# A change to a kernel

A Trainium2 kernel in Tile. Each change is traced through the code before it is run; then its result is given, and at the end why.

## The inputs

From the reference program:

~~~python
D_MODEL = 1024
BATCH = 1
SEQ = 1024
DEPTH = 1
CTX_LEN = 256
GRID_W = 64
HEAD_DIM = 64
GQA_HEADS = 8
GQA_KV_HEADS = 2
GQA_GROUP = GQA_HEADS // GQA_KV_HEADS
DIFF_HEADS = 4
DIFF_V_DIM = 2 * HEAD_DIM
MIX_WIDTH = GQA_HEADS * HEAD_DIM + DIFF_HEADS * DIFF_V_DIM
A_Q_COLS = GQA_HEADS * HEAD_DIM
A_KV_COLS = GQA_KV_HEADS * HEAD_DIM
B_QK_COLS = DIFF_HEADS * 2 * HEAD_DIM
B_V_COLS = DIFF_HEADS * DIFF_V_DIM
QKV_COLS = A_Q_COLS + 2 * A_KV_COLS + 2 * B_QK_COLS + B_V_COLS
Q_BLOCK = 128
ROPE_THETA = 10000.0
N_EXPERTS = 32
TOP_K = 4
D_FF = D_MODEL
SWIGLU_ALPHA = 1.702
SWIGLU_LIMIT = 7.0
EXPERT_BLOCK = 128
N_MOD = 6
EPS = 1e-6
kernel_name = 'hybrid_gqa_diffattn_moe_dit_layer'
_drawn_inputs = setup_inputs
def setup_inputs(seed: int = 0) -> dict:
    key = jax.random.key(seed)
    ks = jax.random.split(key, 21)
    f32 = jnp.float32
    nrm = lambda k, shape, s: jax.random.normal(k, shape, f32) * s
    return {
        'x': nrm(ks[0], (BATCH, SEQ, D_MODEL), 1.0),
        'c': nrm(ks[1], (BATCH, D_MODEL), 1.0),
        'ctx': nrm(ks[2], (BATCH, CTX_LEN, D_MODEL), 1.0),
        'c_ctx': nrm(ks[3], (D_MODEL,), 1.0),
        'w_ada': nrm(ks[4], (DEPTH, D_MODEL, N_MOD * D_MODEL), 0.5 * D_MODEL ** -0.5),
        'b_ada': nrm(ks[5], (DEPTH, N_MOD * D_MODEL), 0.02),
        'g_attn': 1.0 + nrm(ks[6], (DEPTH, D_MODEL), 0.05),
        'w_qkv': nrm(ks[7], (DEPTH, D_MODEL, QKV_COLS), D_MODEL ** -0.5),
        'gqa_q_norm': 1.0 + nrm(ks[8], (DEPTH, HEAD_DIM), 0.05),
        'gqa_k_norm': 1.0 + nrm(ks[9], (DEPTH, HEAD_DIM), 0.05),
        'diff_lambda': nrm(ks[10], (DEPTH, 4, HEAD_DIM), 0.1),
        'diff_subln': 1.0 + nrm(ks[11], (DEPTH, DIFF_V_DIM), 0.05),
        'w_o': nrm(ks[12], (DEPTH, MIX_WIDTH, D_MODEL), MIX_WIDTH ** -0.5),
        'g_ffn': 1.0 + nrm(ks[13], (DEPTH, D_MODEL), 0.05),
        'w_router': nrm(ks[14], (DEPTH, D_MODEL, N_EXPERTS), D_MODEL ** -0.5),
        'b_router': nrm(ks[15], (DEPTH, N_EXPERTS), 0.01),
        'w_in': nrm(ks[16], (DEPTH, N_EXPERTS, D_MODEL, 2 * D_FF), D_MODEL ** -0.5),
        'b_in': nrm(ks[17], (DEPTH, N_EXPERTS, 2 * D_FF), 0.02),
        'w_out': nrm(ks[18], (DEPTH, N_EXPERTS, D_FF, D_MODEL), D_FF ** -0.5),
        'b_out': nrm(ks[19], (DEPTH, N_EXPERTS, D_MODEL), 0.02),
        'g_final': 1.0 + nrm(ks[20], (D_MODEL,), 0.05),
    }
def setup_inputs(seed=0):
    import zlib
    import numpy as np
    out = dict(_drawn_inputs(seed))
    spreads = {}
    factors = {'g_attn': 5.981,
     'gqa_q_norm': 8.0,
     'gqa_k_norm': 8.0,
     'diff_lambda': 3.655,
     'diff_subln': 3.831,
     'b_router': 21.079,
     'b_in': 23.407,
     'b_out': 29.661,
     'g_ffn': 3.292}
    for name, (base, spread) in spreads.items():
        noise = np.random.default_rng([zlib.crc32(name.encode()), seed]).standard_normal(out[name].shape)
        drawn = base * np.exp(spread * noise) if base else spread * noise
        out[name] = __import__('jax').numpy.asarray(drawn.astype(out[name].dtype))
    for name, factor in factors.items():
        out[name] = (out[name] * factor).astype(out[name].dtype)
    return out
~~~

## The kernel

This version passes the check below. Parts that the changes do not touch are left out, as marked.

~~~python
import math
from contextlib import ExitStack
import concourse.bass as bass
import concourse.tile as tile
from concourse import mybir
from concourse.bass import ds
from concourse._compat import with_exitstack
F32 = mybir.dt.float32
F32R = mybir.dt.float32r
BF = mybir.dt.bfloat16
I32 = mybir.dt.int32
U32 = mybir.dt.uint32
AF = mybir.ActivationFunctionType
OP = mybir.AluOpType
AX = mybir.AxisListType
PSUM = bass.MemoryType.PSUM
DRAM = bass.MemoryType.DRAM
D = 1024
# ... lines 19 to 35 left out
class K:
    def __init__(self, ctx, tc, I, out, dbg):
        self.ctx, self.tc, self.nc, self.I, self.out, self.dbg = ctx, tc, tc.nc, I, out, dbg
    def pool(self, name, bufs=1, space=None, ctx=None):
        kw = {"space": space} if space is not None else {}
        return (ctx or self.ctx).enter_context(self.tc.tile_pool(name=name, bufs=bufs, **kw))
    def rsqrt(self, ss, n, scale, tag, eng=None, eps=EPS):
        v, p = eng or self.nc.vector, self.small
        m = p.tile([128, n], F32, name="rs_m", tag=f"{tag}m", bufs=2)
        v.tensor_scalar(m, ss, scale, eps, op0=OP.mult, op1=OP.add)
        y = p.tile([128, n], F32, name="rs_y", tag=f"{tag}y", bufs=2)
        t = p.tile([128, n], F32, name="rs_t", tag=f"{tag}t", bufs=2)
        v.tensor_scalar(y.bitcast(I32), m.bitcast(I32), -0.5, float(0x5F3759DF), op0=OP.mult, op1=OP.add)
        v.tensor_scalar(m, m, -0.5, None, op0=OP.mult)
        for _ in range(3):
# ... lines 51 to 55 left out
            if v is self.nc.gpsimd:
                v.tensor_scalar(t, t, 1.5, None, op0=OP.add)
                v.tensor_tensor(y, y, t, op=OP.mult)
            else:
                v.scalar_tensor_tensor(y, t, 1.5, y, op0=OP.add, op1=OP.mult)
# ... lines 61 to 70 left out
        nc, I = self.nc, self.I
# ... lines 72 to 89 left out
    def stage_a(self):
        nc, I, tc = self.nc, self.I, self.tc
        with ExitStack() as ctx:
            sp = self.pool("a1", ctx=ctx)
            ps = self.pool("aps", space=PSUM, ctx=ctx)
            cols = sp.tile([32, 128], F32, name="cols")
            for i, n in enumerate(("c", "c_ctx", "g_attn")):
# ... lines 97 to 110 left out
            pc = ps.tile([128, 512], F32, name="g", tag="g", bufs=3)
# ... lines 112 to 127 left out
            def to_cols(t):
                with self.ahead('cols'):
                    pt = ps.tile([128, 8, 128], F32, name="t2", tag="t2", bufs=2)
# ... lines 131 to 149 left out
            def ada_steps(b):
                p = ps.tile([128, 512], F32, name="ga", tag="ga", bufs=1)
# ... lines 152 to 155 left out
                def step(k):
# ... lines 157 to 163 left out
                    if k == 6:
                        ba.append(bias_rows(b))
# ... lines 166 to 169 left out
            for k in range(8):
                A0[k]()
                if k in (4, 6, 7):
                    t = (4, 6, 7).index(k)
# ... lines 174 to 178 left out
            def wload(ci, ks):
                with self.ahead(('w', ci)):
                    kind, c0, n, _ = chunks[ci]
                    res = []
                    for k in ks:
# ... lines 184 to 190 left out
                        res.append((wh[:, :n], wl[:, :n]))
# ... lines 192 to 196 left out
            p = ps.tile([128, 4, 128], F32, name="g", tag="g", bufs=3)
            for i in range(4):
                nc.tensor.transpose(p[:, i, :], modr[0][:, 128 * i:128 * i + 128], self.ident)
            A = sp.tile([128, 2, 2, 4], F32, name="A")
            B = sp.tile([128, 2, 2, 4], F32, name="B")
            gcol = cc[:, 16:24].rearrange("p (a b) -> p a b", a=2)
            for s in range(2):
                for j in range(2):
                    nc.vector.tensor_copy(B[:, s, j, :], p[:, :, 32 * j + s])
                    nc.vector.scalar_tensor_tensor(A[:, s, j, :], p[:, :, 32 * (j + 2) + s], 1.0, gcol[:, j, :],
                                                   op0=OP.add, op1=OP.mult)
            A = A.rearrange("p s j i -> p s (j i)")
            B = B.rearrange("p s j i -> p s (j i)")
            hh, hl = {}, {}
            def modulate(t):
                with self.ahead('mod'):
                    s = 0 if t < 8 else 1
                    for k in range(8):
                        if k in (0,2,4,5,7,):
                            nc.vector.tensor_scalar(xT[t][:, k, :], xT[t][:, k, :], A[:, s, k:k + 1],
                                                    B[:, s, k:k + 1], op0=OP.mult, op1=OP.add)
                        else:
                            nc.scalar.activation(xT[t][:, k, :], xT[t][:, k, :], AF.Identity, bias=B[:, s, k:k + 1],
                                                 scale=A[:, s, k:k + 1])
# ... lines 221 to 228 left out
            for i, n in enumerate(("gqa_q_norm", "gqa_k_norm")):
                nc.sync.dma_start(gb[:, i, :], bcast_row(I[n], 0, 64))
            gt = {}
            for i, n in enumerate(("q", "k")):
# ... lines 233 to 258 left out
            def rms_heads(src, nh):
# ... lines 260 to 262 left out
                nc.vector.tensor_reduce(r[:, :nh], s2[:, :nh * 64].rearrange("p (h d) -> p h d", d=64),
                                        axis=AX.X, op=OP.add)
                return self.rsqrt(r[:, :nh], nh, 1.0 / 64, f"rh{nh}")
            def bank():
                return ps.tile([128, 8, 128], F32, name="t2", tag="t2", bufs=2)
# ... lines 268 to 271 left out
            def finish(kind, t, p):
                with self.ahead(('fin', kind)):
# ... lines 274 to 281 left out
                    elif kind == "kava":
# ... lines 283 to 296 left out
                        later.append((step + 3, prep))
# ... lines 298 to 303 left out
                    elif kind == "qa":
# ... lines 305 to 308 left out
                        if t == 0:
# ... lines 310 to 313 left out
                            later.append((step + 3, prep))
                        else:
                            store(self.qd[t * 128:t * 128 + 128, :512], o)
            def gemm(ci, t, W):
                n = chunks[ci][2]
                p = ps.tile([128, 512], F32, name="g", tag="g", bufs=3)
# ... lines 320 to 325 left out
            def ada_sum(b, h, k):
# ... lines 327 to 330 left out
                else:
                    nc.vector.scalar_tensor_tensor(sums[b, h], w, sT[:, k, 0:1], sums[b, h], op0=OP.mult, op1=OP.add)
            def ada_row(b, h):
                if h == 0:
                    mp[b] = ps.tile([128, 512], F32, name="ga", tag="ga", bufs=1)
# ... lines 336 to 340 left out
            for b in (1, 2):
                for h in range(2):
                    for k in range(8):
                        extra.append(lambda b=b, h=h, k=k: ada_sum(b, h, k))
# ... lines 345 to 349 left out
            for ci, (kind, _, _, tiles) in enumerate(chunks):
                nxt = []
                for i, t in enumerate(tiles):
# ... lines 353 to 363 left out
                    while later and later[0][0] <= step:
                        later.pop(0)[1]()
                    if kind in ("qb", "vb"):
                        for _ in range(2):
                            if extra:
                                extra.pop(0)()
                                if len(extra) % 8 == 0:
                                    n = 3 - len(extra) // 8
                                    later.append((step + 1, lambda n=n: ada_row(1 + n // 2, n % 2)))
# ... lines 373 to 380 left out
            for _, f in later:
# ... lines 382 to 414 left out
    def stage_c(self):
        nc, I, tc = self.nc, self.I, self.tc
        with ExitStack() as ctx:
            sp = self.pool("c1", ctx=ctx)
            ps = self.pool("cps", space=PSUM, ctx=ctx)
# ... lines 420 to 422 left out
            def bank():
                return ps.tile([128, 4, 128], F32, name="T", tag="T", bufs=2)
# ... lines 425 to 440 left out
            dl = self.gt2[:, :256].rearrange("p (a d) -> p a d", a=4)
# ... lines 442 to 445 left out
            def scores(Q, kS, pairs):
                M = ps.tile([128, 2, 256], F32, name="SM", tag="SM", bufs=1)
                S = [ps.tile([128, 1024], F32, name=f"S{i}", tag=f"S{i}", bufs=1) for i in range(2)]
# ... lines 449 to 457 left out
            def smax(MS):
                M, S = MS
                mm = self.small.tile([128, 2], F32, name="mm", tag="mm", bufs=3)
                ms = [self.small.tile([128, 1], F32, name="m", tag="m", bufs=6) for _ in range(2)]
# ... lines 462 to 467 left out
            def expo(MS, i, m, l2=None):
                M, S = MS
                P = sp.tile([128, NKEY], F32, name="P", tag="P", bufs=4)
                add = l2 is None
                if add:
# ... lines 473 to 478 left out
                if not add:
                    return P
                nc.vector.tensor_tensor(l, l2[:, 0:1], l2[:, 1:2], op=OP.add)
                return P, l
            def qsteps(t):
                qs = sp.tile([128, 8, 2, 64], F32, name="qs", tag="qs", bufs=1)
                Qs[t] = sp.tile([128, 2, 8, 128], F32R, name="Q", tag="Q", bufs=2)
                f = self.qprep(qs, bank, Qs[t], qr.pop(t))
# ... lines 487 to 489 left out
            def ksteps(t):
                ks = sp.tile([128, 8, 2, 64], F32, name="ks", tag="ks", bufs=1)
                f = self.kprep(ks, bank, kSb, kbr.pop(t), 8, t * 128)
# ... lines 493 to 497 left out
            def probs(u, MS):
# ... lines 499 to 501 left out
                if u < 32:
                    l2 = sp.tile([128, 2, 2], F32, name="l4", tag="l4", bufs=4)
                    with self.ahead(('e0', True)):
                        A = expo(MS, 0, m[0], l2[:, 0, :])
                    with self.ahead(('e1', True)):
                        B = expo(MS, 1, m[1], l2[:, 1, :])
                        ls = sp.tile([128, 2], F32, name="ls", tag="ls", bufs=4)
                        nc.vector.tensor_tensor(ls, l2[:, :, 0], l2[:, :, 1], op=OP.add)
# ... lines 510 to 512 left out
                    SS[u] = (A, B)
                    return
                with self.ahead(('e0', False)):
                    A, lA = expo(MS, 0, m[0])
# ... lines 517 to 522 left out
                nc.vector.scalar_tensor_tensor(A[:, :640], B[:, :640], r, A[:, :640], op0=OP.mult, op1=OP.add)
                nc.vector.scalar_tensor_tensor(A[:, 640:], B[:, 640:], r, A[:, 640:], op0=OP.mult, op1=OP.add)
                SS[u] = (A,)
# ... lines 526 to 528 left out
            for u in range(U + 2):
                t, i = divmod(u, 4)
                tw, pw = [], []
                if 0 <= u - 2 < U:
                    t2, i2 = divmod(u - 2, 4)
                    pv = ps.tile([128, 2, 128], F32, name="pv", tag="pv", bufs=1)
# ... lines 535 to 552 left out
                def tp(g):
                    w = tw[4 * g:4 * g + 4]
                    if w:
                        p = bank()
                        for k, (P, j) in enumerate(w):
                            nc.tensor.transpose(p[:, k, :], P[:, 128 * j:128 * j + 128], self.ident)
                        nc.scalar.activation(PT[u - 1][:, 4 * g:4 * g + len(w), :], p[:, :len(w)], AF.Copy)
                if u < 34:
# ... lines 561 to 565 left out
                    if n:
                        fill.pop(0)()
                    for k in range(5):
                        with self.ahead(('sc', True)):
                            seg[k]()
                        fill.pop(0)()
# ... lines 572 to 607 left out
                if u == 0:
# ... lines 609 to 612 left out
                    nc.vector.tensor_reduce(l2, d4[:, :, 0, :], axis=AX.X, op=OP.add)
# ... lines 614 to 632 left out
        nc, I = self.nc, self.I
# ... lines 634 to 640 left out
    def norm(self, ot, sso, ml):
# ... lines 642 to 646 left out
        nc.gpsimd.tensor_tensor(e2, sso, e2, op=OP.add)
# ... lines 648 to 658 left out
    def stage_d(self):
        nc, I, tc = self.nc, self.I, self.tc
        with ExitStack() as ctx:
            sp = self.pool("d1", ctx=ctx)
            ps = self.pool("dps2", space=PSUM, ctx=ctx)
            gf = sp.tile([128, D], F32, name="gf", tag="xr", bufs=2)
            nc.sync.dma_start(gf, bcast_row(I["g_ffn"], 0, D))
            for j in range(2):
                self.wo.append(self.rt.tile([128, 2, D], F32, name="woc", tag="rout", bufs=2))
# ... lines 668 to 679 left out
            for k in range(8):
# ... lines 681 to 683 left out
                wo.append((wh, wl))
            nc.vector.scalar_tensor_tensor(a2, a2, 1.0, gf, op0=OP.add, op1=OP.mult)
# ... lines 686 to 722 left out
            def shift_logits():
# ... lines 724 to 726 left out
                p = ps.tile([128, 512], F32, name="lg", tag="lg", bufs=2)
# ... lines 728 to 733 left out
            def part_a(t):
# ... lines 735 to 742 left out
                p = ps.tile([128, 2, 512], F32, name="pj", tag="pj", bufs=2)
                parts = [slice(0, D)] if t < NT - 1 else [slice(0, 512), slice(512, D)]
                pf = p.rearrange("p a b -> p (a b)")
                for k, h in [(k, h) for k in range(8) for h in range(2)] if t < NT - 1 else \
                        [(k, h) for h in range(2) for k in range(8)]:
                    wh, wl = wo[k]
                    c = slice(512 * h, 512 * h + 512)
                    self.mm3(p[:, h, :], mh[:, k, :], ml[:, k, :], wh[:, c], wl[:, c], k == 0, k == 7)
                sums = []
                for c in parts:
                    nc.vector.tensor_mul(x1[:, c], pf[:, c], gt1[:, c])
                    nc.vector.tensor_add(x1[:, c], x1[:, c], xr[:, c])
                    sums.append(sp.tile([128, 1], F32, name="s2", tag="s2", bufs=4))
# ... lines 756 to 772 left out
            def main_lists(M4, pos, rec):
# ... lines 774 to 778 left out
                nc.vector.tensor_scalar(val[:, :, 0], d, -1.0, float(-SEQ), op0=OP.mult, op1=OP.add)
# ... lines 780 to 782 left out
                p = ps.tile([128, 512], F32, name="lg", tag="lg", bufs=2)
# ... lines 784 to 786 left out
                def group(c):
# ... lines 788 to 791 left out
                    nc.vector.tensor_copy((self.im, self.gm)[c], p[:, 32 * c:32 * c + 32])
# ... lines 793 to 797 left out
                late.append(group)
# ... lines 799 to 801 left out
            def part_b(t):
                h2, rs = H2.pop(t)
                pt = ps.tile([128, 8, 128], F32, name="pt", tag="pt", bufs=1)
# ... lines 805 to 808 left out
                pl = ps.tile([128, 512], F32, name="lg", tag="lg", bufs=2)
# ... lines 810 to 814 left out
                else:
                    nc.vector.scalar_tensor_tensor(lg, pl[:, :32], rs, cb, op0=OP.mult, op1=OP.add)
# ... lines 817 to 835 left out
                with nc.allow_low_precision("sum of one-hots: exact"):
                    nc.vector.tensor_reduce(Ms, M4.rearrange("p k e -> p e k"), axis=AX.X, op=OP.add)
                pr = ps.tile([128, 512], F32, name="lg", tag="lg", bufs=2)
# ... lines 839 to 843 left out
                nc.vector.tensor_reduce(pos, Mp, axis=AX.X, op=OP.add)
# ... lines 845 to 847 left out
                nc.vector.scalar_tensor_tensor(idx, ixf, float(SLOTS), pos, op0=OP.mult, op1=OP.add)
                nc.vector.tensor_add(cum, cum, Ms)
                for k in range(4):
# ... lines 851 to 857 left out
                    scat.append(i)
            for t in range(NT):
# ... lines 860 to 862 left out
                if t == NT - 1:
                    early.append(early_lists())
                    for k in range(2, 2 + 4):
                        w = self.ri.tile([128, 2048], F32, name="rin", tag="rin", bufs=8)
                        nc.sync.dma_start(w, rows(I["w_in"], k * 128 * 2048, 128, 2048))
                        self.first.append(w)
                if t == 3:
                    shift_logits()
                if t == 2:
                    p = ps.tile([128, 8, 128], F32, name="pt", tag="pt", bufs=1)
# ... lines 873 to 876 left out
                if t == 5:
                    self.first = []
                    for k in range(2):
                        w = self.rt.tile([128, 2 * D], F32, name="rin0", tag="rout", bufs=2)
                        nc.sync.dma_start(w, rows(I["w_in"], k * 128 * 2048, 128, 2048))
                        self.first.append(w)
            ctx.enter_context(tc.manual_schedule())
            part_b(NT - 1)
            pc = ps.tile([128, 512], F32, name="lg", tag="lg", bufs=2)
# ... lines 886 to 892 left out
            nc.vector.tensor_reduce(nb[:, 0:1], gtm, axis=AX.X, op=OP.add)
# ... lines 894 to 905 left out
            nc.vector.tensor_scalar(ob[:, 32:64], ob[:, 32:64], 128.0, 192.0, op0=OP.mult, op1=OP.add)
            nc.vector.tensor_scalar(ob[:, 0:32], ob[:, 0:32], 31.0, None, op0=OP.min)
            nc.vector.scalar_tensor_tensor(ob[:, 0:32], ob[:, 0:32], float(SLOTS), ob[:, 32:64], op0=OP.mult, op1=OP.add)
            nc.vector.tensor_scalar(self.orow, ob[:, 0:32], float(32 * SLOTS - 128), None, op0=OP.min)
            nc.vector.tensor_copy(self.on, ob[:, 64:65])
            late[0](1)
    def biases(self, sp):
        nc, I = self.nc, self.I
        self.mod_row(self.gt2, 5)
        for h in range(4):
            q = slice(32 * h, 32 * h + 32)
            nc.gpsimd.tensor_copy(self.gt2l[q, :], self.gt2[q, 256 * h:256 * h + 256])
        bi, bo = I["b_in"], I["b_out"]
        nc.vector.memset(self.selm.bitcast(F32), 0.0)
        for c in range(2):
            raw = sp.tile([128, 768], F32, name="braw", tag="x1", bufs=2)
            for h in range(2):
                nc.sync.dma_start(raw[32 * h:32 * h + 32, :], rows(bi, 768 * c, 32, 768, 2048))
                q = slice(64 + 32 * h, 96 + 32 * h)
                if c == 0:
                    nc.sync.dma_start(raw[q, :512], rows(bi, 1536, 32, 512, 2048))
                    nc.sync.dma_start(raw[q, 512:], rows(bo, 0, 32, 256, 1024))
                else:
                    nc.sync.dma_start(raw[q, :], rows(bo, 256, 32, 768, 1024))
            b = self.bias[:, 768 * c:768 * c + 768]
            nc.scalar.activation(b, raw, AF.Copy)
            for h in (1, 3):
                q = slice(32 * h, 32 * h + 32)
                nc.vector.tensor_sub(b[q, :], raw[q, :], b[q, :].bitcast(F32))
        for h in range(4):
            q = slice(32 * h, 32 * h + 32)
            nc.vector.tensor_copy(self.selm[q, h // 2, :], self.ident[q, q])
    def stage_e(self):
        nc, I, tc = self.nc, self.I, self.tc
        ep = self.ep
        win, wout = I["w_in"], I["w_out"]
        NE = 32
        with ExitStack() as ctx:
            sp = self.pool("e1", ctx=ctx)
            ps = self.pool("eps", space=PSUM, ctx=ctx)
            ctx.enter_context(tc.manual_schedule())
# ... lines 947 to 953 stand in the diff
                    return sp.tile([128, 2048], F32, name="rin", tag="rinx", bufs=1)
                return self.ri.tile([128, 2048], F32, name="rin", tag="rin", bufs=8)
            def load_in(e, ks=range(8), eng=nc.sync):
                RAW_IN.setdefault(e, list(self.first) if e == 0 else [])
                for k in ks:
                    w = rin()
                    eng.dma_start(w, rows(win, (e * 1024 + k * 128) * 2048, 128, 2048))
                    RAW_IN[e].append(w)
            def load_out(e, cs=range(4), eng=nc.sync):
                R = RAW_OUT.setdefault(e, [None] * 4)
                for c in cs:
                    if e == NE - 1:
                        w = rin()
                    else:
                        w = (self.rt if c < 2 else sp).tile([128, 2048], F32, name="rout", tag="rout", bufs=2)
                    eng.dma_start(w.rearrange("p (k n) -> p k n", k=2),
# ... lines 970 to 978 stand in the diff
                    nc.gpsimd.indirect_dma_start(
                        out=xg, out_offset=None, in_=self.h2d[:, :],
                        in_offset=bass.IndirectOffsetOnAxis(ap=self.im[:, e:e + 1], axis=0))
                XG[e] = [xg]
            def gather_left(e):
                xl = sp.tile([128, 2, 256], F32, name="xgl", tag="xgl", bufs=1)
                for u in range(2):
                    nc.gpsimd.indirect_dma_start(
                        out=xl[:, u, :], out_offset=None, in_=self.h2d.rearrange("t (j d) -> (t j) d", j=4),
                        in_offset=bass.IndirectOffsetOnAxis(ap=self.il[:, u, e:e + 1], axis=0))
                XG[e].append(xl)
            def left_lists():
                LL = sp.tile([32, 64, 2], F32, name="LL", tag="xc", bufs=1)
                nc.sync.dma_start(LL, self.lst.rearrange("(e s) c -> e s c", e=32)[:, 128:192, :])
                jc = sp.tile([128, 1], F32, name="jc")
                for j in range(4):
                    nc.vector.memset(jc[32 * j:32 * j + 32, :], float(j))
                cp = sp.tile([32, 4, 128], F32, name="cp", tag="lnl", bufs=1)
                for u in range(2):
                    for c in range(2):
                        nc.vector.tensor_copy(cp[:, 2 * u + c, :].rearrange("p (j s) -> p j s", j=4),
                                              LL[:, None, 32 * u:32 + 32 * u, c].to_broadcast([32, 4, 32]))
                return cp, jc
            def left_lists2(cp, jc):
                p = ring()[:, :128].rearrange("p (k e) -> p k e", k=4)
                for k in range(4):
                    nc.tensor.transpose(p[:, k, :], cp[:, k, :], self.ident[:32, :32])
                for u in range(2):
                    nc.vector.tensor_scalar(self.il[:, u, :], p[:, 2 * u, :], 4.0, jc, op0=OP.mult, op1=OP.add)
                    nc.vector.tensor_copy(self.gl[:, u, :], p[:, 2 * u + 1, :])
            def sel(e, q, n=128):
                return self.selm[:, q, e:e + 1].to_broadcast([128, n])
            def ring():
                return ps.tile([128, 512], F32, name="r", tag="r", bufs=2)
            def blank():
                p = ring()
                nc.scalar.activation(p, zero.to_broadcast([128, 512]), AF.Copy)
                return p
            def columns(e, g):
                xg = XG[e][0]
                xl = XG[e][1] if g == 2 else None
                if g == 0:
                    x = self.ap.tile([128, 16, 128], F32R, name="xt", tag="Q0" if e else "kSa")
                    XT[e] = x[:, 0:8], x[:, 8:16], sp.tile([128, 4, 128], F32, name="xc", tag="xc", bufs=1)
                xh, xlo, xc = XT[e]
                p = ring()
                for i in range(4):
                    src = xg[:, 512 * g + 128 * i:512 * g + 128 * i + 128] if g < 2 else \
                        xl[:, i // 2, 128 * (i % 2):128 * (i % 2) + 128]
                    nc.tensor.transpose(p[:, 128 * i:128 * i + 128], src, self.ident)
                p3 = p.rearrange("p (k q) -> p k q", k=4)
                if g < 2:
                    nc.scalar.activation(xh[:, 4 * g:4 * g + 4], p3, AF.Copy)
                    nc.vector.tensor_sub(xlo[:, 4 * g:4 * g + 4], p3, xh[:, 4 * g:4 * g + 4].bitcast(F32))
                else:
                    nc.scalar.activation(xc, p3, AF.Copy)
                    XG.pop(e)
            def split_w(src):
                h = sp.tile([128, 1024], F32R, name="wh", tag="wh", bufs=NW)
                l = sp.tile([128, 1024], F32R, name="wl", tag="wl", bufs=NW)
# ... lines 1039 to 1044 left out
            def out_split(e, k):
                HL["out", e, k] = split_w(RAW_OUT[e][k // 2][:, 1024 * (k % 2):1024 * (k % 2) + 1024])
            def in_mm(e, i):
                k, h = divmod(i, 2)
                if i == 0:
                    H[e] = ps.tile([128, 2048], F32, name="H", tag="H", bufs=1)
                for b in (2 * i, 2 * i + 1) if i < 2 else ():
                    c = 512 * b if b < 3 else 0
                    nc.tensor.matmul(H[e][:, 512 * b:512 * b + 512], sel(e, b // 3), self.bias[:, c:c + 512],
                                     start=True, stop=False)
                wh, wl = HL.pop(("in", e, i))
                xh, xlo, _ = XT[e]
                for b in range(2):
                    c = slice(512 * b, 512 * b + 512)
                    self.mm3(H[e][:, 1024 * h + 512 * b:1024 * h + 512 * b + 512], xh[:, k, :], xlo[:, k, :],
                             wh[:, c], wl[:, c], False, k == 7)
            def beyond(e, unit):
                with tc.If(VAL[e] > 128):
                    unit(0)
                    with tc.If(VAL[e] > 160):
                        unit(1)
            def left_in(e):
                xc = XT[e][2]
                ls = L[e]
                VAL[e] = nc.tensor.value_load(self.cnt[0:1, e:e + 1], min_val=0, max_val=1024)
                def unit(u):
                    for f in range(4):
                        o = ls[u][32 * f:32 * f + 32, :]
                        for g in range(2):
                            c = 1024 * g + 256 * f
                            q, c = divmod(c, 1536)
                            nc.tensor.matmul(o[:, 256 * g:256 * g + 256], sel(e, q, 32).bitcast(F32),
                                             self.bias[:, c:c + 256].bitcast(F32), start=g == 0, stop=False,
                                             tile_position=(0, 32 * f))
                    for k in range(8):
                        j, h = divmod(k, 2)
                        for f in range(4):
                            w = RAW_IN[e][k].rearrange("p (g c) -> p g c", g=2)[:, :, 256 * f:256 * f + 256]
                            nc.tensor.matmul(ls[u][32 * f:32 * f + 32, :],
                                             xc[:, 2 * u + h, 32 * j:32 * j + 32], w,
# ... lines 1085 to 1111 stand in the diff
                    x = self.ap.tile([128, 16, 128], F32R, name="at", tag="kSa" if e < NE - 1 else "Q0")
                    ACT[e] = (x[:, 0:8], x[:, 8:16],
                              sp.tile([128, 4, 128], F32, name="ac", tag="ac", bufs=1))
                ah, al, ac = ACT[e]
                p = ring()
                for i in range(4):
                    src = gm[:, 512 * g + 128 * i:512 * g + 128 * i + 128] if g < 2 else \
                        gl[:, i // 2, 128 * (i % 2):128 * (i % 2) + 128]
                    nc.tensor.transpose(p[:, 128 * i:128 * i + 128], src, self.ident)
                p3 = p.rearrange("p (k q) -> p k q", k=4)
                if g < 2:
                    nc.scalar.activation(ah[:, 4 * g:4 * g + 4], p3, AF.Copy)
                    nc.vector.tensor_sub(al[:, 4 * g:4 * g + 4], p3, ah[:, 4 * g:4 * g + 4].bitcast(F32))
                else:
                    nc.scalar.activation(ac, p3, AF.Copy)
# ... lines 1127 to 1133 stand in the diff
                wh, wl = HL.pop(("out", e, k))
                ah, al, _ = ACT[e]
                for b in range(2):
                    c = slice(512 * b, 512 * b + 512)
# ... lines 1138 to 1144 stand in the diff
                                         sel(e, 1, 32).bitcast(F32),
                                         self.bias[:, 512 + 256 * j:768 + 256 * j].bitcast(F32),
                                         start=True, stop=False, tile_position=(0, 32 * j))
                    for k in range(8):
                        jj, h = divmod(k, 2)
                        for j in range(4):
                            nc.tensor.matmul(p[32 * j:32 * j + 32, 256 * u:256 * u + 256],
                                             ac[:, 2 * u + h, 32 * jj:32 * jj + 32],
                                             RAW_OUT[e][k // 2][:, 1024 * (k % 2) + 256 * j:1024 * (k % 2) + 256 * j + 256],
# ... lines 1154 to 1166 stand in the diff
                sc = [nc.gpsimd.indirect_dma_start(
                    out=self.acc[:, :], out_offset=bass.IndirectOffsetOnAxis(ap=self.im[:, e:e + 1], axis=0),
                    in_=o, in_offset=None, compute_op=OP.add)]
                for u in range(2):
                    nc.gpsimd.memset(spacer, 0.0)
                    i = nc.gpsimd.indirect_dma_start(
                        out=self.acc.rearrange("t (j d) -> (t j) d", j=4),
                        out_offset=bass.IndirectOffsetOnAxis(ap=self.il[:, u, e:e + 1], axis=0),
                        in_=ol[:, u, :], in_offset=None, compute_op=OP.add)
                    for x in sc:
                        tc.declare_no_dep(i.ins, x.ins, reason="an expert's tokens are distinct, and so are the dummies")
                    sc.append(i)
            spacer = sp.tile([1, 1], F32, name="spacer")
            zero = sp.tile([128, 1], F32, name="zero")
            nc.vector.memset(zero, 0.0)
            gather_main(0)
            load_in(0, range(6, 8), nc.gpsimd)
            gather_main(1)
            load_in(1, range(2), nc.gpsimd)
            seq = []
            for e in range(NE + 1):
                if e < NE:
                    seq += [("in", e, i) for i in range(16)]
                if e > 0:
                    seq += [("out", e - 1, k) for k in range(8)]
            done = [0, 0]
            def split_ahead(used=0):
                done[1] += used
                while done[0] < min(len(seq), done[1] + NW):
                    kind, e, i = seq[done[0]]
                    if e not in (RAW_IN if kind == "in" else RAW_OUT):
                        break
                    (in_split if kind == "in" else out_split)(e, i)
                    done[0] += 1
# ... lines 1201 to 1236 stand in the diff
                if e == NE - 1:
# ... lines 1238 to 1262 stand in the diff
                        if e < NE - 1:
                            load_out(e)
                        split_ahead()
            result(NE - 1)
    def overflow(self):
        nc, I, tc = self.nc, self.I, self.tc
        with ExitStack() as ctx:
            sp = self.pool("o1", ctx=ctx)
            ps = self.pool("ops", space=PSUM, ctx=ctx)
            one = sp.tile([1, 128], F32, name="one1")
            nc.vector.memset(one, 1.0)
            n = nc.values_load(self.on[0:1, 0:1], min_val=0, max_val=32)
            with tc.For_i(0, n, 1) as i:
                ev = nc.values_load(self.oe[0:1, ds(i, 1)], min_val=0, max_val=31, engines=[mybir.EngineType.SP])
                rv = nc.values_load(self.orow[0:1, ds(i, 1)], min_val=0, max_val=32 * SLOTS - 128,
                                    engines=[mybir.EngineType.SP])
                ll = sp.tile([128, 2], F32, name="oll")
                nc.sync.dma_start(ll, self.lst[ds(rv, 128), :])
                b = sp.tile([1, 3072], F32, name="ob")
                nc.sync.dma_start(b[:, :2048], I["b_in"][0, ds(ev, 1), :])
                nc.sync.dma_start(b[:, 2048:], I["b_out"][0, ds(ev, 1), :])
                ix = sp.tile([128, 1], I32, name="oix")
                nc.vector.tensor_copy(ix, ll[:, 0:1])
                xg = sp.tile([128, D], F32, name="oxg")
                nc.gpsimd.indirect_dma_start(out=xg, out_offset=None, in_=self.h2d[:, :],
                                             in_offset=bass.IndirectOffsetOnAxis(ap=ix[:, 0:1], axis=0))
                def cols(src):
                    c = sp.tile([128, 8, 128], F32, name="oc", tag="oc", bufs=2)
                    for g in range(2):
                        p = ps.tile([128, 4, 128], F32, name="oT", tag="oT", bufs=2)
                        for k in range(4):
                            s = 128 * (4 * g + k)
                            nc.tensor.transpose(p[:, k, :], src[:, s:s + 128], self.ident)
                        nc.scalar.activation(c[:, 4 * g:4 * g + 4, :], p, AF.Copy)
                    return c
                xc = cols(xg)
                H = ps.tile([128, 2048], F32, name="oH")
                for j in range(4):
                    nc.tensor.matmul(H[:, 512 * j:512 * j + 512], one, b[:, 512 * j:512 * j + 512], start=True, stop=False)
                for k in range(8):
                    w = sp.tile([128, 2048], F32, name="ow", tag="ow", bufs=4)
                    nc.sync.dma_start(w, I["w_in"][0, ds(ev, 1), 128 * k:128 * k + 128, :].rearrange("o p n -> (o p) n"))
                    for j in range(4):
                        nc.tensor.matmul(H[:, 512 * j:512 * j + 512], xc[:, k, :], w[:, 512 * j:512 * j + 512],
                                         start=False, stop=k == 7)
                gm = sp.tile([128, D], F32, name="ogm")
                sg = sp.tile([128, D], F32, name="osg")
                ln = sp.tile([128, D], F32, name="oln")
                nc.vector.tensor_scalar(gm, H[:, :1024], 7.0, None, op0=OP.min)
                nc.scalar.activation(sg, gm, AF.Sigmoid, scale=1.702)
                nc.vector.tensor_scalar(ln, H[:, 1024:], 7.0, -7.0, op0=OP.min, op1=OP.max)
                nc.vector.tensor_mul(sg, gm, sg)
                nc.vector.scalar_tensor_tensor(gm, ln, 1.0, sg, op0=OP.add, op1=OP.mult)
                ac = cols(gm)
                y = ps.tile([128, 1024], F32, name="oy")
# ... lines 1318 to 1327 left out
                nc.vector.scalar_tensor_tensor(o, y, ll[:, 1:2], self.gt2, op0=OP.mult, op1=OP.mult)
                nc.gpsimd.indirect_dma_start(out=self.acc[:, :],
                                             out_offset=bass.IndirectOffsetOnAxis(ap=ix[:, 0:1], axis=0),
                                             in_=o, in_offset=None, compute_op=OP.add)
    def final(self):
        nc, I = self.nc, self.I
        with ExitStack() as ctx:
# ... lines 1335 to 1339 left out
            for t in range(NT):
                y.append(sp.tile([128, D], F32, name="y", tag="y", bufs=8))
                nc.sync.dma_start(y[t], self.acc[t * 128:t * 128 + 128, :])
            for g in ((0, 1), (2, 3, 4), (5, 6, 7)):
                s2 = sp.tile([128, 3], F32, name="fs2", tag="fs2", bufs=3)
                for i, t in enumerate(g):
# ... lines 1346 to 1348 left out
                for i, t in enumerate(g):
# ... lines 1350 to 1352 left out
def layer(ctx, tc, I, out, dbg=None, stages="acdef"):
# ... lines 1354 to 1363 left out
    k.gm = ep.tile([128, 32], F32, name="gmain")
    k.il = ep.tile([128, 2, 32], I32, name="il")
    k.gl = ep.tile([128, 2, 32], F32, name="gleft")
# ... lines 1367 to 1369 left out
    k.on = ep.tile([1, 1], I32, name="on")
    k.gt2 = ep.tile([128, D], F32, name="gt2")
# ... lines 1372 to 1412 left out
    I = {n[3:]: nc.dram_tensor(n, a.shape, mybir.dt.from_np(a.dtype), kind="ExternalInput").ap()
         for n, a in arrays.items()}
# ... lines 1415 to 1419 left out
~~~

## The check

Each version is built for the chip and then run in the instruction-level simulator with its race detector on. The run must end, and the outputs must be finite and agree with the reference within bounds. A version can fail by a data race, a semaphore race, a deadlock, NaN or inf, wrong values, a read of memory that it has not written, or a refusal by the build. The simulator fills memory that was never written with NaN and refuses most reads of bytes that still belong to an earlier tile. Tile gives a tile its slot at its first write; tiles of one tag take their slots in the order in which the code first writes them, while other ready work may be reordered; a deadlock over slots is found when the kernel is built.

## Change 1, to the kernel above

~~~diff
--- before.py
+++ after.py
@@ -947,7 +947,7 @@
             RAW_IN, RAW_OUT, XG, XT, ACT, H, L, Y, HL = {}, {}, {}, {}, {}, {}, {}, {}, {}
             VAL = {}
             nrin = [len(self.first) - 2]
-            NW = 5
+            NW = 6
             def rin():
                 nrin[0] += 1
                 if nrin[0] % 9 >= 8:
@@ -970,9 +970,6 @@
                                   bass.AP(tensor=wout.tensor, offset=wout.offset + (e * 1024 + c * 256) * 1024,
                                           ap=[[1024, 128], [128 * 1024, 2], [1, 1024]]))
                     R[c] = w
-            def gather(e):
-                gather_main(e)
-                gather_left(e)
             def gather_main(e):
                 xg = self.xg0 if e == 0 else sp.tile([128, D], F32, name="xg", tag="xg", bufs=1)
                 if e > 0:
@@ -1085,27 +1082,31 @@
                                              start=False, stop=k == 7, tile_position=(0, 32 * f))
                 beyond(e, unit)
             A, AL = {}, {}
-            COLS, KB, ACI, RI, LB, KAB = (1, 3, 4), 5, (3, 5, 7), 1, 11, 6
-            def act_a(e):
+            def clamp_g(e):
                 gm = sp.tile([128, D], F32, name="ga", tag="ga", bufs=1)
+                nc.vector.tensor_scalar(gm, H[e][:, :1024], 7.0, None, op0=OP.min)
+                A[e] = [gm]
+            def gelu(e):
+                nc.scalar.activation(A[e][0], A[e][0], AF.Gelu_apprx_sigmoid)
+            def clamp_l(e):
                 ln = sp.tile([128, D], F32, name="ln", tag="ln", bufs=1)
-                nc.vector.tensor_scalar(gm, H[e][:, :1024], 7.0, None, op0=OP.min)
-                nc.scalar.activation(gm, gm, AF.Gelu_apprx_sigmoid)
                 nc.vector.tensor_scalar(ln, H[e][:, 1024:], 7.0, -7.0, op0=OP.min, op1=OP.max)
-                A[e] = [gm, ln]
-            def act_l(e):
+                A[e].append(ln)
+            def clamp_left(e):
                 gm = sp.tile([128, 2, 256], F32, name="gal", tag="gal", bufs=1)
                 ln = sp.tile([128, 2, 256], F32, name="lnl", tag="lnl", bufs=1)
                 for u in range(2):
                     nc.vector.tensor_scalar(gm[:, u], L[e][u][:, :256], 7.0, None, op0=OP.min)
                     nc.vector.tensor_scalar(ln[:, u], L[e][u][:, 256:], 7.0, -7.0, op0=OP.min, op1=OP.max)
-                nc.scalar.activation(gm, gm, AF.Gelu_apprx_sigmoid)
                 AL[e] = [gm, ln]
-            def act_b(e):
-                gm, ln, gl, ll = A[e] + AL[e]
+            def gelu_left(e):
+                nc.scalar.activation(AL[e][0], AL[e][0], AF.Gelu_apprx_sigmoid)
+            def act(e):
+                gm, ln = A[e]
                 nc.vector.scalar_tensor_tensor(gm, ln, 1.0, gm, op0=OP.add, op1=OP.mult)
-                nc.vector.scalar_tensor_tensor(gl.rearrange("p u c -> p (u c)"), ll.rearrange("p u c -> p (u c)"), 1.0,
-                                               gl.rearrange("p u c -> p (u c)"), op0=OP.add, op1=OP.mult)
+            def act_left(e):
+                gl, ll = [x.rearrange("p u c -> p (u c)") for x in AL[e]]
+                nc.vector.scalar_tensor_tensor(gl, ll, 1.0, gl, op0=OP.add, op1=OP.mult)
             def act_cols(e, g):
                 gm, gl = A[e][0], AL[e][0]
                 if g == 0:
@@ -1127,7 +1128,8 @@
                     A.pop(e)
             def out_mm(e, k):
                 if k == 0:
-                    Y[e] = [ps.tile([128, 512], F32, name="y", tag="y", bufs=2) for _ in range(2)]
+                    y = ps.tile([128, 1024], F32, name="y", tag="y", bufs=1)
+                    Y[e] = [y[:, :512], y[:, 512:], y]
                     for b in range(2):
                         nc.tensor.matmul(Y[e][b], sel(e, 1), self.bias[:, 512 + 512 * b:1024 + 512 * b],
                                          start=True, stop=False)
@@ -1138,7 +1140,7 @@
                     self.mm3(Y[e][b], ah[:, k, :], al[:, k, :], wh[:, c], wl[:, c], False, k == 7)
             def left_out(e):
                 ac = ACT[e][2]
-                p = Y[e][2]
+                p = Y[e][3]
                 def unit(u):
                     for j in range(4):
                         nc.tensor.matmul(p[32 * j:32 * j + 32, 256 * u:256 * u + 256],
@@ -1154,13 +1156,10 @@
                                              start=False, stop=k == 7, tile_position=(0, 32 * j))
                 beyond(e, unit)
             def result(e):
-                y0, y1, yl = Y.pop(e)
-                o = sp.tile([128, D], F32, name="o", tag="o", bufs=1)
-                for b, y in enumerate((y0, y1)):
-                    c = slice(512 * b, 512 * b + 512)
-                    nc.vector.scalar_tensor_tensor(o[:, c], y, self.gm[:, e:e + 1], self.gt2[:, c],
-                                                   op0=OP.mult, op1=OP.mult)
-                ol = sp.tile([128, 2, 256], F32, name="ol", tag="ol", bufs=1)
+                y, yl = Y.pop(e)[2:]
+                o = sp.tile([128, D], F32, name="o", tag="ln", bufs=1)
+                nc.vector.scalar_tensor_tensor(o, y, self.gm[:, e:e + 1], self.gt2, op0=OP.mult, op1=OP.mult)
+                ol = sp.tile([128, 2, 256], F32, name="ol", tag="lnl", bufs=1)
                 for u in range(2):
                     nc.vector.scalar_tensor_tensor(ol[:, u], yl[:, 256 * u:256 * u + 256], self.gl[:, u, e:e + 1],
                                                    self.gt2l, op0=OP.mult, op1=OP.mult)
@@ -1201,36 +1200,73 @@
             columns(0, 0)
             split_ahead()
             columns(0, 1)
+            def around_in(e, i, side):
+                if e == 0:
+                    if (i, side) == (0, '>'):
+                        LLS.extend(left_lists())
+                    if (i, side) == (2, '>'):
+                        left_lists2(*LLS)
+                        gather_left(0)
+                        load_out(0, range(2, 4), nc.gpsimd)
+                    if i in (9, 10) and side == '>':
+                        columns(1, i - 9)
+                    if (i, side) == (11, '>'):
+                        columns(0, 2)
+                        gather_left(1)
+                        L[e] = [blank(), blank()]
+                else:
+                    if (i, side) == (0, '<') and e > 1:
+                        result(e - 2)
+                    if i in (2, 4, 6) and side == '<':
+                        act_cols(e - 1, i // 2 - 1)
+                    if (i, side) == (8, '>'):
+                        columns(e, 2)
+                        if e + 1 < NE:
+                            gather_left(e + 1)
+                    if (i, side) == (9, '<'):
+                        L[e] = [blank(), blank()]
+                if (i, side) == (15, '<'):
+                    clamp_g(e)
+            def around_out(e, k, side):
+                if e < NE:
+                    if (k, side) == (0, '<'):
+                        gelu(e)
+                    if (k, side) == (2, '>'):
+                        gelu_left(e)
+                if e < NE - 1:
+                    if (k, side) == (3, '<'):
+                        columns(e + 1, 0)
+                        columns(e + 1, 1)
+                    if (k, side) == (6, '<'):
+                        act(e)
+                    if (k, side) == (7, '>'):
+                        act_left(e)
+                if e == NE - 1:
+                    if (k, side) == (3, '<'):
+                        act(e)
+                        act_left(e)
+                    if k in (5, 6, 7) and side == '<':
+                        act_cols(e, k - 5)
+                if (k, side) == ((7 if e == NE - 1 else 4), '>'):
+                    Y[e - 1].append(blank())
+            LLS = []
             for e in range(NE + 1):
                 if 0 < e < NE - 1:
-                    gather(e + 1)
+                    gather_main(e + 1)
                 for i in range(16 if e < NE else 0):
                     in_mm(e, i)
+                    around_in(e, i, '<')
                     if e > 0 or i < 13:
                         split_ahead(1)
                     else:
                         done[1] += 1
-                    if i == RI and e > 1:
-                        result(e - 2)
-                    if i in ACI and e > 0:
-                        act_cols(e - 1, ACI.index(i))
-                    if i == 0 and e == 0:
-                        LLS = left_lists()
-                    if i == 2 and e == 0:
-                        left_lists2(*LLS)
-                        gather_left(0)
-                        load_out(0, range(2, 4), nc.gpsimd)
-                    if i in (9, 10) and e == 0:
-                        columns(1, i - 9)
-                    if i == 11 and e == 0:
-                        columns(0, 2)
-                        gather_left(1)
-                    if i == LB:
-                        L[e] = [blank(), blank()]
+                    around_in(e, i, '>')
                 if e == NE:
                     result(e - 2)
+                if e == 0:
+                    gelu(0)
                 if e < NE:
-                    act_a(e)
+                    clamp_l(e)
                     left_in(e)
                 if e + 1 < NE:
                     load_in(e + 1, range(8) if e else range(2, 8))
@@ -1238,25 +1274,19 @@
                     load_out(e)
                 if e == 0:
                     load_out(0, range(2))
-                    act_l(0)
+                    clamp_left(0)
+                    gelu_left(0)
                     split_ahead()
-                    columns(1, 2)
                 elif e < NE:
-                    act_l(e)
+                    clamp_left(e)
                 for k in range(8 if e > 0 else 0):
                     out_mm(e - 1, k)
+                    around_out(e, k, '<')
                     split_ahead(1)
-                    if e < NE:
-                        if k in COLS and e + 1 < NE:
-                            columns(e + 1, COLS.index(k))
-                        if k == (KAB if e < NE - 1 else 3):
-                            act_b(e)
-                        if e == NE - 1 and k in (5, 6, 7):
-                            act_cols(e, (5, 6, 7).index(k))
-                    if k == KB:
-                        Y[e - 1].append(blank())
+                    around_out(e, k, '>')
                 if e == 0:
-                    act_b(e)
+                    act(e)
+                    act_left(e)
                 if e > 0:
                     left_out(e - 1)
                     if e < NE:
~~~

### Trace

1. The hunks, in order.
- `NW` 5 to 6: tags "wh", "wl" get six slots; `split_ahead` looks one item further.
- `gather` removed; the loop calls `gather_main` alone.
- `act_a`, `act_l`, `act_b` split into `clamp_g`, `gelu`, `clamp_l`, `clamp_left`, `gelu_left`, `act`, `act_left`; tags "ga", "ln", "gal", "lnl", one slot each.
- `out_mm`: PSUM tag "y" becomes one [128, 1024] tile; `Y[e]` has three entries.
- `left_out`: reads `Y[e][3]`.
- `result`: one operation over 1024 columns; `o` moves to tag "ln", `ol` to tag "lnl".
- `around_in`, `around_out`: new positions for `result`, `act_cols`, `columns`, `gather_left`, `blank`, `clamp_g`, `gelu`, `act`.
- Last hunk: `columns(1, 2)` leaves the `e == 0` branch.

2. SBUF. A [128, 1024] 4-byte tile is 4 KiB a partition. `NW` adds 2 × 4 = 8 KiB. Tag "o" (4 KiB) and tag "ol" (2 KiB) disappear; "ln" is 4 KiB and "lnl" 2 KiB, the sizes of `o` and `ol`. Net growth is 2 KiB; the other pools are left out, so no total can be formed.

3. PSUM. H takes 4 banks, "r" 2, "y" 2 KiB × 2 = 2: eight banks as before. Each matmul writes `Y[e][b]`, 512 fp32, one bank, and each bank's group opens with `start=True`. The new `scalar_tensor_tensor(o, y, ...)` reads two banks and has one PSUM input; the Trainium skill, "Advanced Engine Details and Errata", states that trn2 can read several banks in one instruction. `Y[e]` is `[y0, y1, y]`, the appended `blank()` is index 3, and `[2:]` unpacks two entries. Indices agree.

4. Tags "ln" and "lnl": can a first write wait on a reader behind it? Order for "ln": ln(0) after in(0), read by `act(0)`; ln(1) after in(1), read by `act(1)` at k = 6; o(0) at e = 2, i = 0, read by its scatter; ln(2) after in(2). Each reader is written before the next tile. At the end: `act(31)` at k = 3 of e = 31, o(30) at e = 32, o(31) last. For "lnl": `cp` is read by `left_lists2` at i = 2, then lnl(0), `act_left(0)`, lnl(1), `act_left(1)` at k = 7, ol(0), lnl(2). The chain is linear, with no cycle.

5. Ring "r", two slots, trip e = 2. The yl(0) blank was written at e = 1, k = 4, and holds slot A until `result(0)`. `result(0)` now comes at i = 0 and frees it. `act_cols(1, 0..2)` at i = 2, 4, 6 and `columns(2, 2)` at i = 8 are each evacuated at once. `L[2]` takes both slots at i = 9; `clamp_left(2)` frees them before the out loop. The two `columns(3, g)` tiles at k = 3 pass through, then yl(1) at k = 4 holds one slot. For e = 31: `act_cols(31, ..)` at k = 5, 6, 7 on side '<', yl(30) at k = 7 on side '>', then `left_out(30)`. For e = 32: `result(30)` first, yl(31) at k = 4. At most two tiles are live at every point.

6. `clamp_g(e)` at (15, '<'). With `k, h = divmod(i, 2)`, columns 0:1024 (h = 0) finish at i = 14 with k = 7. The read of `H[e][:, :1024]` follows i = 15 in program order, so banks 0 and 1 are complete; i = 15 writes banks 2 and 3. gm(e) needs the "ga" slot: gm(e−1) is last read by `act_cols(e − 1, 1)` at i = 4. `A.pop(e)` is keyed by expert, so `A[e]` is untouched. `gelu` precedes `act` in all three cases: e = 0 directly, k = 0 against 6 or 3, and `gelu_left` k = 2 against 7 or 3.

7. Tags "xgl", "xg", "Q0", "kSa". xl(e+1) is gathered directly after `columns(e, 2)` has read xl(e). `XG[e + 1]` exists by then, from `gather_main(e + 1)` at the trip's start (or the prologue for 1). xg(e+1) follows `columns(e, 1)` of the trip before. x(e+1) on "Q0" is written at k = 3, after in(e) has read x(e); `act_cols(31, 0)` takes "Q0" after in(31). These close.

8. `columns(1, 0)` and `columns(1, 1)` run at e = 0, i = 9, 10; `around_out` is not reached for e = 0 (`range(8 if e > 0 else 0)`), so they are not repeated. At e = 1, k = 3 gives `columns(2, ·)`. Every expert gets each group once.

9. Tag "xc", one slot. `columns(e, 0)` calls `tile()` for xc(e), but the slot comes at the first write, `nc.scalar.activation(xc, p3, AF.Copy)` in `columns(e, 2)`. Write order: `LL` at e = 0, i = 0, read within `left_lists`; xc(0) at i = 11, read by `left_in(0)`; xc(1) at e = 1, i = 8, after `left_in(0)`; xc(e) at i = 8 of trip e, read by `left_in(e)` after the in loop. The tile() calls for xc(1) and xc(e+1) come earlier but take nothing. `left_in(e)` reads `XT[e][2]` after its write on every trip.

10. `split_ahead` with six slots. `seq` runs in0 (16 items), in1, out0, in2, out1. Splits go up to `done[1] + 6`; `done[1]` rises after `in_mm` has popped the item, so at most six are unread and slot reuse waits only on a matmul already written. Does the longer reach cross a missing load? At e = 0, i = 9 gives `done[1]` = 10, reach 16. At i = 10 item 16 is in(1, 0); i = 12 reaches 19, so items 16, 17, 18. `in_split` is left out; by `divmod(i, 2)` these are k = 0, 0, 1, inside `load_in(1, range(2))`. From i = 13 no split is issued until `load_in(1, range(2, 8))` is done. A seventh slot would have reached item 19, still k = 1. For out0, reached from i = 10 of e = 1: all four chunks were loaded at e = 0. For in(e+1), e > 0: `load_in(e + 1)` loads all eight before the first `split_ahead` that reaches them.

11. Rotation of "rin". in(e+1) loads reuse slots of in(e), whose readers, the splits and `left_in(e)`, are written before `load_in(e + 1)`. Unchanged positions. The splits of in(e+1) start at out k = 2 of trip e (reach 3 + 6 = 9 items past the start of out), after those loads.

12. `result(e − 2)` at i = 0 reads y(e−2) and yl(e−2), written by `out_mm` and `left_out` in trip e − 1. y(e−1) is first written after the in loop, so the single "y" slot is free. Slots skipped by `beyond` hold the zeros of `blank()`, finite. In `result`, `o` and `ol` are fully written by VectorE before the scatters read them. The `declare_no_dep` lines are untouched; reuse of the "ln" slot by `clamp_l(e)` waits on the release of `o`, which depends on the scatter that reads it. VectorE then stalls on a GpSimd DMA issued sixteen matmul steps earlier, which needs nothing later.

13. Weighing. No printed line gives a cycle, an unwritten read or an illegal operand. The riskiest new accesses are the write of `ln` in `clamp_l(e)` over the slot of `o`, closed by `result(e - 2)` standing at (0, '<') after `act(e − 1)`, and the extra split at e = 0, i = 12, closed by `load_in(1, range(2))`. The remaining exposure is the 2 KiB of SBUF growth against a total that cannot be formed. The forecast is a pass.

Verdict before the run: it passes the check (chance of passing: 82 in 100).

### Result

The version deadlocked.

~~~text
DeadlockException: Deadlock detected!
Tile ac_26828 (needed by I-26868, InstActivation from kernel.py::1127) is waiting for a slot of tag 'ac' (without tag= or offset=, a tile's tag is its name) of pool 'e1' (bufs=1); all of that tag's slots are held by ac_26490.
If the tiles on a line above must be live at the same time, raise bufs= for their tag or give some of them another tag.
  line 1446, in kernel: with tile.TileContext(nc) as tc:
~~~

## Trying a fix

The message says that `nc.scalar.activation(ac, p3, AF.Copy)` waits for the single slot of tag "ac", held by an earlier `ac`. In trip e = 31, `act_cols(31, 2)` writes ac(31) at (7, '<'), while ac(30) is released only by `left_out(30)`, after the loop. `left_out(30)` writes into `Y[30][3]`, whose `blank()` the change puts at (7, '>'). That `blank()` is also a ScalarE activation, so it queues behind ac(31): ac(31) waits for `left_out(30)`, which waits for the blank behind ac(31). The old `KB = 5` put the blank before `act_cols(31, 2)`. The repair puts it ahead again. Position (6, '>') is the last that does so and leaves every other new position alone; a second "ac" slot would cost 2 KiB of SBUF.

~~~diff
--- before.py
+++ after.py
@@ -1248,5 +1248,5 @@
                     if k in (5, 6, 7) and side == '<':
                         act_cols(e, k - 5)
-                if (k, side) == ((7 if e == NE - 1 else 4), '>'):
+                if (k, side) == ((6 if e == NE - 1 else 4), '>'):
                     Y[e - 1].append(blank())
             LLS = []
~~~

With yl(30) blanked before `act_cols(31, 2)`, `left_out(30)` needs nothing behind ac(31) in ScalarE's queue, so it can release ac(30). Ring "r" stays within two slots: the blank takes the slot of `act_cols(31, 0)`, and `act_cols(31, 2)` the slot of `act_cols(31, 1)`, both evacuated earlier. No space is added. The remaining risk is a fault this deadlock hid, such as a race; the other one-slot tags show no cycle. Chance of passing: 88 in 100.

The patched version passed the check.

The run confirms that moving one `blank()` ahead of `act_cols(31, 2)` ends the deadlock, and that the SBUF growth fits the build; the patched version was not run on a chip. The patch cures the fault for the check. It gives up one step of delay for that blank, so yl(30) holds its ring slot longer. Issuing `act_cols(31, 2)` after `left_out(30)` would be another place to mend, untested, so the blank was not the only thing that could be moved.

## Why change 1 failed

The rule that decides the case is the message's: a tile waits while all slots of its tag are held. Under `tc.manual_schedule()` nothing that the release of that slot needs may stand behind the waiting instruction on the same engine, or behind another instruction, on any engine, that itself waits for it. The passing kernel also ran `act_cols(31, 2)` before `left_out(30)`, and was protected only because the blank came two matmul steps earlier.

On a chip. The build stops while the instructions are being ordered, so no program exists and nothing reaches a chip.

The trace in hindsight. No step followed tag "ac". Step 5 wrote down the fatal order: "For e = 31: `act_cols(31, ..)` at k = 5, 6, 7 on side '<', yl(30) at k = 7 on side '>', then `left_out(30)`". It counted only ring "r" and closed with "At most two tiles are live at every point", without checking where `act_cols(31, 2)` evacuates its tile. The printed `tag="ac", bufs=1`, with `ac = ACT[e][2]` in `left_out`, shows that destination still held by expert 30. Step 13's "No printed line gives a cycle" is therefore false.

Step 12's "sixteen matmul steps earlier" is one too many: `result(e - 2)` follows `in_mm(e, 0)`, so fifteen steps lie between it and `clamp_l(e)`. This has no bearing on the failure.

To carry over. When instructions of a hand-ordered loop are reordered, find each first write that must wait because all slots of its tag are held, and list what the release of a slot needs, directly or through other instructions. None of it may stand behind that write on its engine, or behind another instruction that waits for that write. Do this separately for each trip whose order differs, such as the last.
